# Score matmuls of the full-band attention tiles: the cross-term product issued in two halves of the contraction

A Trainium2 kernel in Tile, reviewed for correctness before it was run.

## The reference

~~~python
import math
import jax, jax.numpy as jnp
from jax import lax
import numpy as np
D_MODEL = 1024
BATCH = 1
SEQ = 1024
DEPTH = 1
CHUNK = 64
D_MIX = D_MODEL
POOL_W = D_MIX // 2
POOL_WINDOWS = (2, 4, 8, 16)
N_POOL = len(POOL_WINDOWS)
POOL_GROUP = POOL_W // N_POOL
ATT_W = D_MIX - POOL_W
N_HEADS = 8
HEAD_DIM = ATT_W // N_HEADS
LEFT_CHUNKS = 8
BAND = (LEFT_CHUNKS + 1) * CHUNK
MAX_REL = 128
N_REL = 2 * MAX_REL + 1
D_FF = 2816
CONV_K = 3
PLE_DIM = 256
IN_COLS = POOL_W + 3 * ATT_W
EPS = 1e-6
kernel_name = "hybrid_pool_chunkattn_convffn_ple"
def rmsnorm(x, g):
    xf = x.astype(jnp.float32)
    y = xf * lax.rsqrt(jnp.mean(xf * xf, axis=-1, keepdims=True) + EPS)
    return (y * g.astype(jnp.float32)).astype(x.dtype)
def pool_mixer(u, w, b, scale):
    B, S, _ = u.shape
    ug = u.reshape(B, S, N_POOL, POOL_GROUP).astype(jnp.float32)
    cs = jnp.cumsum(ug, axis=1)
    cs = jnp.concatenate([jnp.zeros_like(cs[:, :1]), cs], axis=1)
    t = jnp.arange(S)
    pooled = []
    for gi, win in enumerate(POOL_WINDOWS):
        start = jnp.maximum(t + 1 - win, 0)
        cnt = (t + 1 - start).astype(jnp.float32)
        s = cs[:, t + 1, gi] - cs[:, start, gi]
        pooled.append(s / cnt[None, :, None])
    y = (jnp.stack(pooled, axis=2) - ug).astype(u.dtype)
    y = jnp.einsum('bsgc,gcd->bsgd', y, w) + b.reshape(N_POOL, POOL_GROUP)
    return y.reshape(B, S, POOL_W) * scale
def _rel_index():
    i = np.arange(CHUNK)[:, None]
    j = np.arange(BAND)[None, :]
    dist = i + LEFT_CHUNKS * CHUNK - j
    return (np.clip(dist, -MAX_REL, MAX_REL) + MAX_REL).astype(np.int32)
def chunk_attention(q, k, v, rel_bias):
    B, S, H, Dh = q.shape
    nc = S // CHUNK
    pad = LEFT_CHUNKS * CHUNK
    kp = jnp.pad(k, ((0, 0), (pad, 0), (0, 0), (0, 0)))
    vp = jnp.pad(v, ((0, 0), (pad, 0), (0, 0), (0, 0)))
    bias = rel_bias.astype(jnp.float32)[:, _rel_index()]
    qc = q.reshape(B, nc, CHUNK, H, Dh).transpose(1, 0, 2, 3, 4)
    scale = 1.0 / math.sqrt(Dh)
    band_pos = jnp.arange(BAND)
    def one_chunk(args):
        c, qb = args
        kb = lax.dynamic_slice_in_dim(kp, c * CHUNK, BAND, axis=1)
        vb = lax.dynamic_slice_in_dim(vp, c * CHUNK, BAND, axis=1)
        s = jnp.einsum('bqhd,bkhd->bhqk', qb, kb).astype(jnp.float32) * scale + bias
        valid = band_pos + c * CHUNK >= pad
        s = jnp.where(valid[None, None, None, :], s, -jnp.inf)
        pr = jax.nn.softmax(s, axis=-1).astype(vb.dtype)
        return jnp.einsum('bhqk,bkhd->bqhd', pr, vb)
    out = lax.map(one_chunk, (jnp.arange(nc), qc))
    return out.transpose(1, 0, 2, 3, 4).reshape(B, S, H * Dh)
def causal_dwconv(h, w, b):
    S = h.shape[1]
    hp = jnp.pad(h, ((0, 0), (CONV_K - 1, 0), (0, 0)))
    y = hp[:, 0:S] * w[0]
    for kk in range(1, CONV_K):
        y = y + hp[:, kk:kk + S] * w[kk]
    return y + b
def setup_inputs(seed: int = 0) -> dict:
    key = jax.random.key(seed)
    ks = jax.random.split(key, 20)
    f32 = jnp.float32
    nrm = lambda k, shape, s: (jax.random.normal(k, shape, f32) * s).astype(f32)
    return {
        "x": nrm(ks[0], (BATCH, SEQ, D_MODEL), 1.0),
        "p": nrm(ks[1], (DEPTH, BATCH, SEQ, PLE_DIM), 1.0),
        "norm_mix_g": 1.0 + nrm(ks[2], (DEPTH, D_MODEL), 0.02),
        "w_in": nrm(ks[3], (DEPTH, D_MODEL, IN_COLS), D_MODEL ** -0.5),
        "pool_w": nrm(ks[4], (DEPTH, N_POOL, POOL_GROUP, POOL_GROUP), POOL_GROUP ** -0.5),
        "pool_b": nrm(ks[5], (DEPTH, POOL_W), 0.01),
        "pool_scale": 1.0 + nrm(ks[6], (DEPTH, POOL_W), 0.1),
        "rel_bias": nrm(ks[7], (DEPTH, N_HEADS, N_REL), 0.5),
        "w_out": nrm(ks[8], (DEPTH, D_MIX, D_MODEL), 0.5 * D_MIX ** -0.5),
        "norm_ffn_g": 1.0 + nrm(ks[9], (DEPTH, D_MODEL), 0.02),
        "w_up": nrm(ks[10], (DEPTH, D_MODEL, 2 * D_FF), D_MODEL ** -0.5),
        "conv_w": nrm(ks[11], (DEPTH, CONV_K, D_FF), CONV_K ** -0.5),
        "conv_b": nrm(ks[12], (DEPTH, D_FF), 0.01),
        "w_down": nrm(ks[13], (DEPTH, D_FF, D_MODEL), 0.5 * D_FF ** -0.5),
        "norm_ple_g": 1.0 + nrm(ks[14], (DEPTH, D_MODEL), 0.02),
        "w_ple_gate": nrm(ks[15], (DEPTH, D_MODEL, D_MODEL), D_MODEL ** -0.5),
        "b_ple_gate": nrm(ks[16], (DEPTH, D_MODEL), 0.01),
        "w_ple": nrm(ks[17], (DEPTH, PLE_DIM, D_MODEL), 0.5 * PLE_DIM ** -0.5),
        "final_g": 1.0 + nrm(ks[18], (D_MODEL,), 0.02),
    }
def reference(x, p, norm_mix_g, w_in, pool_w, pool_b, pool_scale, rel_bias, w_out,
              norm_ffn_g, w_up, conv_w, conv_b, w_down, norm_ple_g, w_ple_gate,
              b_ple_gate, w_ple, final_g):
    B, S, _ = x.shape
    h = x
    for i in range(DEPTH):
        hn = rmsnorm(h, norm_mix_g[i])
        z = hn @ w_in[i]
        u = z[..., :POOL_W]
        q, k, v = jnp.split(z[..., POOL_W:], 3, axis=-1)
        q = q.reshape(B, S, N_HEADS, HEAD_DIM)
        k = k.reshape(B, S, N_HEADS, HEAD_DIM)
        v = v.reshape(B, S, N_HEADS, HEAD_DIM)
        a = pool_mixer(u, pool_w[i], pool_b[i], pool_scale[i])
        o = chunk_attention(q, k, v, rel_bias[i])
        h = h + jnp.concatenate([a, o], axis=-1) @ w_out[i]
        hn = rmsnorm(h, norm_ffn_g[i])
        up = hn @ w_up[i]
        gt, val = up[..., :D_FF], up[..., D_FF:]
        gt = causal_dwconv(gt, conv_w[i], conv_b[i])
        h = h + (jax.nn.gelu(gt, approximate=False) * val) @ w_down[i]
        hn = rmsnorm(h, norm_ple_g[i])
        gate = jax.nn.sigmoid(hn @ w_ple_gate[i] + b_ple_gate[i])
        h = h + gate * (p[i] @ w_ple[i])
    return rmsnorm(h, final_g)
_drawn_inputs = setup_inputs
def setup_inputs(seed=0):
    import zlib
    import numpy as np
    out = dict(_drawn_inputs(seed))
    spreads = {}
    factors = {'norm_mix_g': 8.0,
     'pool_b': 42.288,
     'rel_bias': 3.711,
     'norm_ffn_g': 6.795,
     'conv_b': 39.396,
     'norm_ple_g': 64.0,
     'b_ple_gate': 64.0,
     'final_g': 8.423,
     'p': 2.801,
     'w_ple_gate': 4.211,
     'w_ple': 2.81}
    for name, (base, spread) in spreads.items():
        noise = np.random.default_rng([zlib.crc32(name.encode()), seed]).standard_normal(out[name].shape)
        drawn = base * np.exp(spread * noise) if base else spread * noise
        out[name] = __import__('jax').numpy.asarray(drawn.astype(out[name].dtype))
    for name, factor in factors.items():
        out[name] = (out[name] * factor).astype(out[name].dtype)
    return out
~~~

## The kernel before

This version passed the check below.

Parts that the change does not touch are left out, as marked.

~~~python
import numpy as np
import concourse.bass as bass
import concourse.tile as tile
from concourse import mybir
F32 = mybir.dt.float32
F32R = mybir.dt.float32r
AF = mybir.ActivationFunctionType
ALU = mybir.AluOpType
P = 128
SEQ = 1024
D = 1024
KT = D // P
NTOK = SEQ // P
N_HEADS = 8
HD = 64
BANDT = 5
FF = 2816
NF = FF // P
PLE = 256
MAX_REL = 128
WINDOWS = (2, 4, 8, 16)
HIST = 16
EPS = 1e-6
BIG = 3.0e38
C_GMIX = 0
C_CW = C_GMIX + KT
C_CB = C_CW + 3 * NF
C_PB = C_CB + NF
C_PS = C_PB + 4
C_GF = C_PS + 4
C_GP = C_GF + KT
C_BG = C_GP + KT
C_GL = C_BG + KT
NVEC = C_GL + KT
FORMS = {
# ... lines 36 to 43 left out
DOWN_W = {1: ((0, 0),), 2: ((0, 1),), 5: ((1, 0), (1, 1)), 4: ((1, 1),), 6: ((0, 0),), 7: ((1, 0), (0, 0)), 3: ((0, 1),)}
DOWN_A = {1: ((0, 0),), 2: ((1, 0),), 5: ((0, 0), (0, 1)), 4: ((1, 0), (0, 0), (0, 1), (1, 1)), 6: ((1, 1),),
          7: ((0, 1), (1, 1)), 3: ((1, 1),)}
DOWN_ORDER = (1, 2, 5, 4, 6, 7, 3)
GROWING_W, GROWING_A, NEGATIVE = (5, 6, 3), (5, 6), (2, 4, 7)
OUT_ORDER = (4, 5, 6, 7, 0, 1, 2, 3)
FILL = 164
BASE = 2.0
LATER = 3
DRAIN = 4
WARM = 9
AHEAD = 60
# ... lines 56 to 69 left out
def trunk(tc, xT, pT, vecs, w_qk0, w_in, w_v, bias, counts, pool_w, w_out, w_up, w_down,
          w_gate, w_ple, out):
    nc = tc.nc
    act, dve, pe, pool, sp = nc.scalar, nc.vector, nc.tensor, nc.gpsimd, nc.sync
    with tc.tile_pool(name="sb", bufs=1) as sb, \
            tc.tile_pool(name="ps", bufs=1, space=bass.MemoryType.PSUM) as pp, \
            tc.manual_schedule(engines={mybir.EngineType.PE}):
        vec = sb.tile([P, NVEC], F32, name="vec")
        small = sb.tile([P, 88], F32, name="small")
        R = sb.tile([P, 32768], F32R, name="R")
        F = sb.tile([P, 15488], F32, name="F")
        ident = sb.tile([P, P], F32, name="ident")
        PS = pp.tile([P, 8, 512], F32, name="PS")
        b_pool = tc.tile_pool(name="b1", bufs=1)
        B = b_pool.__enter__().tile([P, 8192], F32R, name="B")
        KW = 256
        def r(kb, n):
            if kb >= 128:
                return B[:, int((kb - 128) * KW):int((kb - 128) * KW) + n]
            return R[:, int(kb * KW):int(kb * KW) + n]
        def f(kb, n):
            return F[:, int(kb * KW):int(kb * KW) + n]
        def rv(ap):
            return ap.bitcast(F32)
        def mm3(ps, ahi, alo, bhi, blo, first, last, more=False):
            pe.matmul(ps, ahi, bhi, start=first, stop=False, skip_group_check=more)
            pe.matmul(ps, ahi, blo, start=False, stop=False, skip_group_check=more)
            pe.matmul(ps, alo, bhi, start=False, stop=last, skip_group_check=more)
        def split(src, hi, lo, pinned=False):
            both = (act.activation(hi, src, AF.Copy),
                    dve.tensor_tensor(lo, src, rv(hi), ALU.subtract))
            if pinned:
                for i in both:
                    tc.keep_in_program_order(i)
        mhalf = small[:, 0:1]
        pool.memset(mhalf, -0.5)
        pool.memset(ident, 0.0)
        pool.affine_select(out=ident, in_=ident, compare_op=ALU.not_equal, fill=1.0, base=0,
                           pattern=[[-1, P]], channel_multiplier=1)
        act.activation(small[:, 1:2], mhalf, AF.Exp)
        rstd_tok = small[:, 8:16]
        st = [small[:, 56 + 3 * i:59 + 3 * i] for i in range(3)]
        sa = [small[:, b:b + 3] for b in (24, 27, 30, 33, 66, 69)]
        cnt = small[:, 40:56]
        xh = [r(32 * h, 8192) for h in range(2)]
        XTH = [a[:, 0:4096].rearrange("p (k t) -> p k t", k=KT) for a in xh]
        XTL = [a[:, 4096:8192].rearrange("p (k t) -> p k t", k=KT) for a in xh]
        V = r(64, 8192).rearrange("p (k h c) -> p k h c", k=NTOK, h=N_HEADS)
        stacks = []
        for s in range(2):
            base = r(96 + 12 * s, 3072).rearrange("p (a t) -> p a t", a=3)
            stacks.append((base[:, 0], base[:, 1], base[:, 2]))
        wring = [(r(120 + 8 * s, 1024).rearrange("p (k c) -> p k c", k=KT),
                  r(124 + 8 * s, 1024).rearrange("p (k c) -> p k c", k=KT)) for s in range(2)]
        PT = [r(136 + 12 * s, 3072).rearrange("p (x k q) -> p x k q", x=2, k=6) for s in range(2)]
        raw = [f(4 * s, 1024) for s in range(2)]
        rstd_bc = f(8, 1024)
        biasb = [f(12 + 2.5 * s, 640) for s in range(2)]
        Sb = [f(b, 640) for b in (17, 19.5, 57.5)]
        o32 = f(22, 4096).rearrange("p (h t) -> p h t", h=4)
        qk32 = [f(38 + 4 * s, 1024) for s in range(2)]
        U = f(38, 4 * (HIST + SEQ)).rearrange("p (g t) -> p g t", g=4)
        T1 = f(54.25, 272)
        T2 = f(55.3125, 272)
        otmp = f(56.375, 256)
        xraw = [f(22 + 4 * k, 1024) for k in range(KT)]
        wvraw = [f(12 + 2 * s, 512) for s in range(4)]
        ones = small[:, 76:77]
        dve.memset(ones, 1.0)
        rawo = [f(2 * s, 512) for s in range(4)]
        rawn = [0, 0]
        def load(src, n=1024):
            t = raw[rawn[0] % 2][:, 0:n]
            rawn[0] += 1
            sp.dma_start(t, src)
            return t
        w0h = r(112, 2048).rearrange("p (k c) -> p k c", k=KT)
        w0l = r(120, 2048).rearrange("p (k c) -> p k c", k=KT)
        wv1 = [r(b, 2048).rearrange("p (k c) -> p k c", k=KT) for b in (128, 136)]
        wv2 = [r(b, 2048).rearrange("p (k c) -> p k c", k=KT) for b in (120, 128)]
        VT0 = 3
        def v_mm(t, k, ps, wv):
            ts_ = slice((t % 4) * P, (t % 4 + 1) * P)
            mm3(ps, XTH[t // 4][:, k, ts_], XTL[t // 4][:, k, ts_], wv[0][:, k], wv[1][:, k],
                k == 0, k == KT - 1)
        def v_ps(t):
            return PS[:, (4, 5, 6, 4, 5, 6, 7, 3)[t], 0:256]
        def start_mm(k):
            for h in range(2):
                for c in range(2):
                    mm3(PS[:, 2 * c + h], w0h[:, k, c * P:(c + 1) * P], w0l[:, k, c * P:(c + 1) * P],
                        XTH[h][:, k], XTL[h][:, k], k == 0, k == KT - 1)
        def start_v(k):
            for t in range(VT0):
                v_mm(t, k, v_ps(t), wv1)
        wq = f(0, 2048).rearrange("p (k c) -> p k c", k=KT)
        warm = r(152, 512)
        dve.memset(rv(warm), 0.0)
        for _ in range(WARM):
            pe.matmul(PS[:, 7], warm[:, 0:P], warm, start=True, stop=True)
        for k in range(KT):
            xs = xraw[k]
            for h in range(2):
                sp.dma_start(xs[:, h * 512:(h + 1) * 512], xT[k, :, h * 512:(h + 1) * 512])
                if k == 0 and h == 0:
                    act.dma_start(vec, vecs)
                if (k, h) in ((0, 0), (0, 1), (3, 1)):
                    ka, ke = {(0, 0): (0, 1), (0, 1): (1, 4), (3, 1): (4, 8)}[k, h]
                    sp.dma_start(wq[:, ka:ke], w_qk0[:, ka * 256:ke * 256].rearrange("p (k c) -> p k c", c=256))
                if k % 2 and h == 0:
                    sp.dma_start(wvraw[k // 2], w_v[0, :, (k - 1) * 256:(k + 1) * 256])
            g = vec[:, C_GMIX + k:C_GMIX + k + 1]
            for h in range(2):
                xk = xs[:, h * 512:(h + 1) * 512]
                act.activation(XTH[h][:, k], xk, AF.Copy, scale=g)
                dve.scalar_tensor_tensor(XTL[h][:, k], xk, g, rv(XTH[h][:, k]), ALU.mult, ALU.subtract)
                if h == 0:
                    split(wq[:, k], w0h[:, k], w0l[:, k])
            if k % 2:
                wv = wvraw[k // 2].rearrange("p (k c) -> p k c", k=2)
                split(wv, wv1[0][:, k - 1:k + 1], wv1[1][:, k - 1:k + 1])
            act.activation(xs, xs, AF.Square)
            if k:
                dve.tensor_tensor(xraw[0], xraw[0], xs, ALU.add)
            if k < KT - 1:
                start_mm(k)
            if k:
                start_v(k - 1)
        sp.dma_start(cnt, counts)
        for t in range(NTOK):
            pe.matmul(PS[:, 7, t:t + 1], xraw[0][:, t * P:(t + 1) * P], ones, start=True, stop=True)
        dve.tensor_scalar(rstd_tok, PS[:, 7, 0:NTOK], 1.0 / D, EPS, ALU.mult, ALU.add)
        pool.tensor_tensor(rstd_tok, rstd_tok, mhalf.to_broadcast([P, NTOK]), ALU.pow)
        start_mm(KT - 1)
        start_v(KT - 1)
        def v_out(t, half, ps):
            s = rstd_tok[:, t:t + 1]
            pv = ps.rearrange("p (h c) -> p h c", h=4)
            hs = slice(4 * half, 4 * half + 4)
            hi, lo = V[:, t, hs, 0:HD], V[:, t, hs, HD:2 * HD]
            act.activation(hi, pv, AF.Copy, scale=s)
            dve.scalar_tensor_tensor(lo, pv, s, rv(hi), ALU.mult, ALU.subtract)
        def qk_out(c, h, ps):
            hs = slice(h * 512, (h + 1) * 512)
            dve.tensor_tensor(qk32[c][:, hs], ps, rstd_bc[:, hs], ALU.mult)
        def qk_stack(j):
            Q1, K1, K2 = stacks[j]
            a = slice(HD * j, HD * j + HD)
            b = slice(HD * (1 - j), HD * (1 - j) + HD)
            q, k = qk32[0], qk32[1]
            todo = []
            for h in range(2):
                z = slice(h * 512, (h + 1) * 512)
                todo += [
                    lambda z=z: act.activation(Q1[a, z], q[a, z], AF.Copy, scale=-0.125),
                    lambda z=z: dve.scalar_tensor_tensor(Q1[b, z], q[a, z], -0.125, rv(Q1[a, z]),
                                                         ALU.mult, ALU.subtract),
                    lambda z=z: act.activation(K2[a, z], k[a, z], AF.Copy),
                    lambda z=z: dve.tensor_tensor(K2[b, z], k[a, z], rv(K2[a, z]), ALU.subtract),
                    lambda z=z: act.activation(K1[b, z], k[a, z], AF.Copy),
                    lambda z=z: dve.tensor_copy(K1[a, z], rv(K2[b, z])),
                ]
            return todo
        later = []
        def run_later(n):
            for fn in later[:n]:
                fn()
            del later[:n]
        def rstd_rows(h):
            for t in range(4):
                pe.transpose(PS[:, 7, t * P:(t + 1) * P], rstd_tok[:, 4 * h + t:4 * h + t + 1].to_broadcast([P, P]),
                             ident)
            act.activation(rstd_bc[:, h * 512:(h + 1) * 512], PS[:, 7], AF.Copy)
            for c in range(2):
                qk_out(c, h, PS[:, 2 * c + h])
        def v_tile(t):
            for k in range(KT):
                v_mm(t, k, v_ps(t), wv1)
        for t in range(VT0):
            v_out(t, 0, v_ps(t))
        for t in range(VT0, NTOK):
            if t < VT0 + 2:
                rstd_rows(t - VT0)
            v_tile(t)
            v_out(t, 0, v_ps(t))
        later += qk_stack(0)
        run_later(len(later))
        later += qk_stack(1)
        for s in range(2):
            dve.memset(rv(PT[s][:, :, 0, P:2 * P]), 0.0)
            dve.memset(rv(PT[s][:, :, 5, 0:P]), 0.0)
        def load_bias(h):
            b = biasb[h % 2]
            sp.dma_start(b, bias[h])
            act.activation(b, b, AF.Copy, scale=-1.0)
            pool.memset(b[0:64, 576:640], BIG)
            pool.memset(b[64:128, 0:64], BIG)
        def keys(i):
            t = i % NTOK
            k0 = max(0, t - 4)
            return i // NTOK, t, k0, t + 1 - k0
        def scores(i):
            h, t, k0, nk = keys(i)
            Q1, K1, K2 = stacks[h % 2]
            b = biasb[h % 2]
            q = Q1[:, t * P:(t + 1) * P]
            S = Sb[i % 3]
            s_ = st[i % 3]
            n, ki = nk * P, k0 * P
            if nk == BANDT:
                for z in range(2):
                    ks = slice(ki + 320 * z, ki + 320 * z + 320)
                    pe.matmul(PS[:, 4 + z, 0:320], q, K2[:, ks], start=True, stop=False)
                    pe.matmul(PS[:, 4 + z, 0:320], q, K1[:, ks], start=False, stop=True)
                dve.tensor_tensor_reduce(
                    S.rearrange("p (a b) -> p a b", a=2), PS[:, 4:6, 0:320],
                    b.rearrange("p (a b) -> p a b", a=2), 1.0, BIG, ALU.add, ALU.min, s_[:, 0:1])
            else:
                nn = max(n, 256)
                z = 4 + t % 2
                pe.matmul(PS[:, z, 0:nn], q, K2[:, ki:ki + nn], start=True, stop=False)
                pe.matmul(PS[:, z, 0:nn], q, K1[:, ki:ki + nn], start=False, stop=True)
                dve.tensor_tensor_reduce(S[:, 0:n], PS[:, z, 0:n], b[:, 640 - n:640],
                                         1.0, BIG, ALU.add, ALU.min, s_[:, 0:1])
            act.activation(S[:, 0:n], S[:, 0:n], AF.Exp, bias=s_[:, 0:1], scale=-1.0, accum_out=s_[:, 1:2])
            dve.reciprocal(s_[:, 2:3], s_[:, 1:2])
            if i % 3 == 0:
                act.activation(S[:, 0:n], S[:, 0:n], AF.Copy, scale=s_[:, 2:3])
            else:
                dve.tensor_scalar(S[:, 0:n], S[:, 0:n], s_[:, 2:3], None, ALU.mult)
        def probs_t(i):
            h, t, k0, nk = keys(i)
            S = Sb[i % 3]
            w = i // 2
            pt = PT[w % 2]
            pst = PS[:, 6:8].rearrange("p a b -> p (a b)")[:, 0:nk * P]
            for j in range(nk):
                pe.transpose(pst[:, j * P:(j + 1) * P], S[:, j * P:(j + 1) * P], ident)
            pst = pst.rearrange("p (k q) -> p k q", k=nk)
            i0 = k0 - (t // 2 * 2 - 4)
            qs = slice(t % 2 * P, (t % 2 + 1) * P)
            hi = pt[:, 0, i0:i0 + nk, qs]
            lo = pt[:, 1, i0:i0 + nk, qs]
            with tc.high_priority(AHEAD):
                act.activation(hi, pst, AF.Copy)
                dve.tensor_tensor(lo, pst, rv(hi), ALU.subtract)
        def values(wi):
            h, w = wi // 4, wi % 4
            pt = PT[wi % 2]
            ks = list(range(max(0, 2 * w - 4), 2 * w + 2))
            O = PS[:, 2 + wi % 2, 0:256]
            for n_, k in enumerate(ks):
                idx = k - (2 * w - 4)
                pe.matmul(O, V[:, k, h], pt[:, 0, idx], start=n_ == 0, stop=False)
                pe.matmul(O, V[:, k, h], pt[:, 1, idx], start=False, stop=n_ == len(ks) - 1)
            j = h % 2
            a = slice(HD * j, HD * j + HD)
            c = slice(HD * (1 - j), HD * (1 - j) + HD)
            with tc.high_priority(AHEAD):
                act.activation(otmp[a], O[c], AF.Copy)
                dve.tensor_tensor(o32[a, h // 2, w * 256:(w + 1) * 256], O[a], otmp[a], ALU.add)
        nw = [0]
        bankn = [0]
        def project(ct, evac, heads=0, eng=dve):
            hi, lo = wring[nw[0] % 2]
            nw[0] += 1
            t = load(w_in[ct]).rearrange("p (k c) -> p k c", k=KT)
            for ks in (slice(0, 4), slice(4, 8)):
                act.activation(hi[:, ks], t[:, ks], AF.Copy)
                eng.tensor_tensor(lo[:, ks], t[:, ks], rv(hi[:, ks]), ALU.subtract)
            for h in range(2):
                bankn[0] += 1
                bank = bankn[0] % 2
                for k in range(KT):
                    mm3(PS[:, bank], hi[:, k], lo[:, k], XTH[h][:, k], XTL[h][:, k], k == 0, k == KT - 1)
                    yield True
                while stacked[0] < heads:
                    yield False
                if heads:
                    run_later(len(later))
                with tc.high_priority(AHEAD):
                    evac(h, PS[:, bank])
        def qk_evac(p, c, h, ps):
            qk_out(c, h, ps)
        def project_v():
            for z in range(2):
                t = load(w_v[1, :, z * 1024:(z + 1) * 1024]).rearrange("p (k c) -> p k c", k=4)
                for k in range(0, 4, 2):
                    split(t[:, k:k + 2], wv2[0][:, 4 * z + k:4 * z + k + 2], wv2[1][:, 4 * z + k:4 * z + k + 2])
            for t in range(NTOK):
                bankn[0] += 1
                bank = bankn[0] % 2
                for k in range(KT):
                    v_mm(t, k, PS[:, bank, 0:256], wv2)
                    if k % 2:
                        yield True
                with tc.high_priority(AHEAD):
                    v_out(t, 1, PS[:, bank, 0:256])
                v_ready.append(t)
        def project_qk(p):
            for c in range(2):
                yield from project(4 + 4 * c + p, lambda h, ps, c=c: qk_evac(p, c, h, ps), 2 * p)
            qk_ready.add(p)
        def project_u(g):
            def evac(h, ps):
                hs = slice(h * 512, (h + 1) * 512)
                dve.tensor_tensor(U[:, g, HIST + h * 512:HIST + (h + 1) * 512], ps, rstd_bc[:, hs], ALU.mult)
            pool.memset(U[:, g, 0:HIST], 0.0)
            yield from project(g, evac)
            win = WINDOWS[g]
            eng = pool if g >= 2 else dve
            for q in (3, 2, 1, 0):
                n = HIST + 256
                u = U[:, g, q * 256:q * 256 + n]
                src, dst, m, lo_ = u, T1, 1, 0
                while m < win:
                    lo_ += m
                    later.append(lambda d=dst[:, lo_:n], x=src[:, lo_:n], y=src[:, lo_ - m:n - m]:
                                 eng.tensor_tensor(d, x, y, ALU.add))
                    src, dst = dst, (T2 if dst is T1 else T1)
                    m *= 2
                later.append(lambda q=q, u=u, src=src: pool_out(g, q, u, src, eng))
        def pool_out(g, q, u, src, eng):
            win, n, f0 = WINDOWS[g], HIST + 256, HIST
            if q == 0:
                f0 = HIST + win
                eng.tensor_tensor(src[:, HIST:f0], src[:, HIST:f0], cnt[:, 0:win], ALU.mult)
                eng.tensor_tensor(u[:, HIST:f0], src[:, HIST:f0], u[:, HIST:f0], ALU.subtract)
            if g >= 2:
                eng.tensor_tensor(src[:, f0:n], src[:, f0:n], cnt[:, win - 1:win].to_broadcast([P, n - f0]), ALU.mult)
                eng.tensor_tensor(u[:, f0:n], src[:, f0:n], u[:, f0:n], ALU.subtract)
            else:
                eng.scalar_tensor_tensor(u[:, f0:n], src[:, f0:n], 1.0 / win, u[:, f0:n], ALU.mult, ALU.subtract)
        def mix(g):
            if g == 2:
                t = load(pool_w, 512)
                split(t, pwh, pwl)
            yh, yl = ya[g % 2]
            a32 = a32s[g % 2]
            split(U[:, g, HIST:], yh, yl)
            for h in range(2):
                hs = slice(h * 512, (h + 1) * 512)
                ps = PS[:, 6 + h]
                gs = slice(g * P, (g + 1) * P)
                mm3(ps, pwh[:, gs], pwl[:, gs], yh[:, hs], yl[:, hs], True, True)
                act.activation(a32[:, hs], ps, AF.Identity, bias=pbs[:, g:g + 1],
                               scale=vec[:, C_PS + g:C_PS + g + 1])
                split(a32[:, hs], catp[h][:, g, 0], catp[h][:, g, 1])
        def out_weights(n, cs):
            for c in cs:
                t = rawo[rawn[1] % 4]
                rawn[1] += 1
                sp.dma_start(t, w_out[n, c])
                split(t.rearrange("p (d m) -> p d m", d=4), wo[n][:, :, c, 0], wo[n][:, :, c, 1])
        def out_mm(d, h, bank, cs, first, last):
            for i, c in enumerate(cs):
                cat = cato[h] if c >= 4 else catp[h]
                w_ = wo[d // 4][:, d % 4, c]
                mm3(PS[:, bank], w_[:, 0], w_[:, 1], cat[:, c % 4, 0], cat[:, c % 4, 1],
                    first and i == 0, last and i == len(cs) - 1)
        catp = [r(16 * h, 4096).rearrange("p (c x t) -> p c x t", c=4, x=2) for h in range(2)]
        cato = [r(64 + 16 * h, 4096).rearrange("p (c x t) -> p c x t", c=4, x=2) for h in range(2)]
        ya = [(r(144 + 8 * s, 1024), r(148 + 8 * s, 1024)) for s in range(2)]
        pwh, pwl = r(128, 512), r(130, 512)
        a32s = [f(8, 1024), f(12, 1024)]
        pbs = small[:, 72:76]
        dve.tensor_tensor(pbs, vec[:, C_PB:C_PB + 4], vec[:, C_PS:C_PS + 4], ALU.mult)
        wo = [r(b, 8192).rearrange("p (d c x m) -> p d c x m", d=4, c=8, x=2) for b in (32, 96)]
        def rest():
            yield from project_qk(1)
            yield from project_qk(2)
            yield from project_v()
            yield from project_qk(3)
            yield from project_u(2)
            yield from project_u(3)
            yield from project_u(0)
            yield from project_u(1)
        qk_ready, v_ready = set(), []
        fill = rest()
        NI = N_HEADS * NTOK
        credit = 0.0
        room = fill_room()
        stacked = [2]
        def stack_up(i):
            while stacked[0] < N_HEADS and stacked[0] // 2 in qk_ready and i >= (stacked[0] - 1) * NTOK - 1:
                later.extend(qk_stack(stacked[0] % 2))
                stacked[0] += 1
        load_bias(0)
        for i in range(NI + 3):
            if i < NI:
                h, t, k0, nk = keys(i)
                if t == 0:
                    while stacked[0] <= h:
                        next(fill)
                        stack_up(i - 1)
                    if h:
                        run_later(len(later))
                    if h + 1 < N_HEADS:
                        load_bias(h + 1)
                scores(i)
                stack_up(i)
                credit += room[i]
            else:
                credit += DRAIN
            due = 2 <= i < NI + 2
            n_ = int(credit)
            for z in range(n_):
                if due and z >= n_ // 2:
                    probs_t(i - 2)
                    due = False
                if next(fill, True) is False:
                    break
                credit -= 1
            if due:
# ... lines 484 to 498 left out
        HS = [slice(0, 512), slice(512, 1024)]
        H = [f(8 + 4 * d, 1024) for d in range(KT)]
# ... lines 501 to 505 left out
        class Norm:
            def __init__(self, ts, acc, sq, ssq_bank, out_bank, whole=True):
                self.whole = whole
                self.ts, self.acc, self.sq, self.n = ts, acc, sq, 0
# ... lines 510 to 525 left out
            def sums(self):
                for t in range(self.nt):
                    ts_ = slice(t * P, (t + 1) * P)
                    pe.matmul(self.ssq[:, t:t + 1], self.acc[:, ts_], ones, start=True, stop=self.whole)
                    if not self.whole:
                        pe.matmul(self.ssq[:, t:t + 1], self.q[:, ts_], ones, start=False, stop=True)
                dve.tensor_scalar(self.s, self.ssq, 1.0 / D, EPS, ALU.mult, ALU.add)
                pool.tensor_tensor(self.s, self.s, mhalf.to_broadcast([P, self.nt]), ALU.pow)
            def rows(self, dst=None):
                for t in range(self.nt):
                    pe.transpose(self.out[:, t * P:(t + 1) * P], self.s[:, t:t + 1].to_broadcast([P, P]), ident)
                if dst is not None:
                    act.activation(dst, self.out, AF.Copy)
# ... lines 539 to 543 left out
        for z, d in enumerate(first_d):
            out_mm(d, 0, first_b[z], attn, True, False)
            if 1 <= z <= 4:
                mix((2, 3, 0, 1)[z - 1])
# ... lines 548 to 552 left out
        norm_a = Norm(HS[0], tmp[0], tmp[2:3], 6, 6)
        norm_b = Norm(HS[1], tmp[1], tmp[3:4], 6, 6, False)
        for z, d in enumerate(first_d):
            out_mm(d, 0, first_b[z], pooled, False, True)
            dve.tensor_tensor(H[d][:, HS[0]], H[d][:, HS[0]], PS[:, first_b[z]], ALU.add)
            norm_a.add(d)
        b_pool.__exit__(None, None, None)
        v_pool = tc.tile_pool(name="v", bufs=1)
        V = v_pool.__enter__().tile([P, SEQ], F32, name="V")
        t_pool = tc.tile_pool(name="b2", bufs=1)
        TB = t_pool.__enter__().tile([P, 7168], F32, name="TB")
# ... lines 564 to 587 left out
        held = {}
        used = [False] * len(rawu)
        def fetch(upto):
            while fetched[0] < len(loads) and loads[fetched[0]][0] < upto and not used[fetched[0] % len(rawu)]:
                _, owner, (v, z) = loads[fetched[0]]
                i = fetched[0] % len(rawu)
                fetched[0] += 1
                used[i] = True
                fi = owner if isinstance(owner, int) else owner[0]
                newest[0] = sp.dma_start(rawu[i], w_up[fi, v, :, z * 512:(z + 1) * 512])
# ... lines 598 to 600 left out
        def prepare(upto):
            while prepared[0] < min(upto, len(order)):
# ... lines 603 to 628 left out
                for q in done_with:
                    used[q] = False
        def product(bank, first):
            i = done[0]
# ... lines 633 to 647 left out
        for z, d in enumerate((0, 4, 1, 5, 2, 6, 3, 7)):
            k = z // 2
            out_mm(d, 1, z % 6, range(8), True, True)
            dve.tensor_tensor(H[d][:, HS[1]], H[d][:, HS[1]], PS[:, z % 6], ALU.add)
            norm_b.add(d)
# ... lines 653 to 750 left out
        d_pool = tc.tile_pool(name="yd", bufs=1, space=bass.MemoryType.DRAM)
        dp = d_pool.__enter__()
        Yd = {fi: dp.tile([P, SEQ], F32, name=f"Yd{fi}") for fi in range(NF - 2)}
# ... lines 754 to 789 left out
        def parts(side, g, n):
            if (side, g, n) == ("a", 4, 4):
                return DOWN_A[4][::3], False
            own, growing = (DOWN_W, GROWING_W) if side == "w" else (DOWN_A, GROWING_A)
            return own[n], n in growing[1:]
# ... lines 795 to 835 left out
        nsplit, ndown = [0], [0]
        def split_next(pinned=False):
            if nsplit[0] == len(sequence) or nsplit[0] > ndown[0]:
                return
# ... lines 840 to 843 left out
            if (g, n) == (4, 4):
                pinned = True
                for j in range(2):
                    t = raws["a", "one", j]
# ... lines 848 to 880 left out
        for fi in range(4):
            up(fi, negative(fi))
            if fi == 0:
                b_pool = tc.tile_pool(name="bq", bufs=1)
                bp = b_pool.__enter__()
                B = bp.tile([P, 3072], F32R, name="BQ")
                RW = bp.tile([P, 4096], F32, name="RW")
# ... lines 888 to 897 left out
            if fi == 2:
# ... lines 899 to 902 left out
                ask()
                split_next(True)
        places = [(1, 5), (2, 6), (3,), (0, 4)]
        for fi in range(4, NF - 3):
# ... lines 907 to 923 left out
        def late_pairs(n):
            for _ in range(n):
# ... lines 926 to 928 left out
                with tc.issue_after(newest[0].ins):
                    sp.dma_start(t, src)
                split(t, hi, lo, True)
        up(last_f[0], None, downs(last_f[0], (3, 5)))
        hooks = downs(last_f[1], (0, 2, 4, 6))
# ... lines 934 to 938 left out
        b_pool = tc.tile_pool(name="po", bufs=1)
        PO = b_pool.__enter__().tile([P, 7168], F32, name="PO")
# ... lines 941 to 947 left out
        ng = [0]
        def gate_weights(ks):
            for k in ks:
                t = rawg[ng[0] % 3]
                ng[0] += 1
# ... lines 953 to 1008 left out
        HH = f(8, 8192).rearrange("p (d t) -> p d t", d=KT)
# ... lines 1010 to 1020 left out
        def turn(es):
            for t in range(2):
                for e in es:
                    pe.transpose(PS[:, turned[t][e // 4], e % 4 * P:(e % 4 + 1) * P],
                                 H[e][:, 768 + t * P:896 + t * P], ident)
        zt = [f(2 * s, 512) for s in range(4)]
        groups = [(0, 512), (512, 768), (768, 1024)]
        last = [Norm(slice(0, 512), f(40, 512), [f(42, 512)], 4, 1),
                Norm(slice(512, 768), f(52.25, 256), [f(53.25, 256)], 4, 0),
                Norm(slice(768, 1024), f(54.25, 256), [f(55.25, 256)], 4, 1, False)]
        gate_banks = (7, 2, 3)
        NG = len(groups)
# ... lines 1033 to 1059 left out
        for t in range(2):
            ts_ = slice(t * P, (t + 1) * P)
            pe.matmul(norm.ssq[:, t:t + 1], norm.acc[:, ts_], ones, start=True, stop=False)
            pe.matmul(norm.ssq[:, t:t + 1], norm.q[:, ts_], ones, start=False, stop=True)
        dve.tensor_scalar(norm.s, norm.ssq, 1.0 / D, EPS, ALU.mult, ALU.add)
        pool.tensor_tensor(norm.s, norm.s, mhalf.to_broadcast([P, 2]), ALU.pow)
# ... lines 1066 to 1077 left out
def _layout(i):
# ... lines 1079 to 1098 left out
    d["counts"] = np.tile((1.0 / np.arange(1, 17)).astype(np.float32)[None, :], (P, 1))
# ... lines 1100 to 1106 left out
def kernel(**inputs):
    import concourse.bacc as bacc
    from concourse.bass_utils import run_bass_kernel_spmd
    data = _layout({k: np.asarray(v) for k, v in inputs.items()})
    nc = bacc.Bacc("TRN2", target_bir_lowering=False, num_devices=1, dynamic_dma_scratch_size=1024)
    arrays, args = {}, []
    for name, a in data.items():
        arrays[f"in_{name}"] = a
        args.append(nc.dram_tensor(f"in_{name}", a.shape, mybir.dt.from_np(a.dtype), kind="ExternalInput").ap())
    out = nc.dram_tensor("out_h", (D * SEQ,), F32, kind="ExternalOutput").ap()
# ... lines 1117 to 1122 left out
~~~

## The change

For query tiles that see a full five-tile band, the second score product (`Q1` against `K1`) is issued as two 64-row matmuls placed on the upper and lower row groups of the PE array. The two halves hold the two cross terms of the hi/lo split, and both add onto the partial sum that the `K2` product opened. The halves start at partitions 0 and 64, which `tile_position` repeats, so they occupy separate row tiles and the second weight load and stream can overlap the first. Short-band tiles keep the single 128-row product.

~~~diff
--- before.py
+++ after.py
@@ -279,9 +279,10 @@
             if nk == BANDT:
                 for z in range(2):
                     ks = slice(ki + 320 * z, ki + 320 * z + 320)
                     pe.matmul(PS[:, 4 + z, 0:320], q, K2[:, ks], start=True, stop=False)
-                    pe.matmul(PS[:, 4 + z, 0:320], q, K1[:, ks], start=False, stop=True)
+                    pe.matmul(PS[:, 4 + z, 0:320], q[0:64], K1[0:64, ks], start=False, stop=False, tile_position=(0, 0))
+                    pe.matmul(PS[:, 4 + z, 0:320], q[64:128], K1[64:128, ks], start=False, stop=True, tile_position=(64, 0))
                 dve.tensor_tensor_reduce(
                     S.rearrange("p (a b) -> p a b", a=2), PS[:, 4:6, 0:320],
                     b.rearrange("p (a b) -> p a b", a=2), 1.0, BIG, ALU.add, ALU.min, s_[:, 0:1])
             else:
~~~

## The check

The check is the build for the chip, then a run in the instruction-level simulator with its race detector on. The run must end, and the outputs must be finite and agree with the reference within bounds. The ways it can end:

A. it passes
B. a data race: two accesses to the same memory (SBUF, PSUM or DRAM) that nothing orders, a PSUM bank conflict among them
C. a semaphore race: a wait that different increments can meet, or an increment or clear that is not ordered with a wait and can change what the wait sees
D. deadlock or hang: instructions wait on each other for ever, whether the build finds the cycle, the simulator stops, or the run times out
E. NaN or inf turns up in an output or on the way
F. wrong values: finite, but they differ from the reference by more than the check allows
G. a read of memory that was never written or still holds another tile's data, or an access out of bounds
H. the build refuses the kernel: no space, an operand or instruction that the hardware rules do not allow, or a check of the builder such as low-precision accumulation
I. the chip stops the program with an error

## The review, before the run

**Scope.** The changed branch runs when `nk == BANDT`, that is t = 4..7 for each of 8 heads. That gives 32 score tiles with two `z` passes each, so 64 pairs of half matmuls. The `else` branch is untouched.

**Arithmetic: safe.** `qk_stack(j)` puts q_hi in rows `a` and q_lo in rows `b` of `Q1`. It puts k_lo in `K1[a]` and k_hi in `K1[b]`. Contracting rows 0:64 and 64:128 separately and adding gives the same q_hi·k_lo + q_lo·k_hi for either parity of head. Only the fp32 summation order differs.

**Shapes and positions: safe on paper.** Each half has a stationary operand of 64×128 and a moving operand of 64×320, and the output is 128×320 fp32 (1280 bytes, inside one 2 KiB bank). The start partitions 0 and 64 agree with `tile_position=(0, 0)` and `(64, 0)`. The output starts at partition 0, so column tile 0 is right. No other matmul in the parts shown passes `tile_position`. Float32r operands on a row tile are therefore a new form here, and a builder refusal is possible but not indicated.

**Accumulation flags: safe if the writes happen in turn.** The `K2` matmul has `start=True` and covers columns 0:320 on all four quadrants. The halves have `start=False`, and only the last has `stop=True`. No second group opens in the bank before that stop.

**SBUF operands: safe.** `Q1`, `K1` and `K2` are read over the same bytes as before, and their writers in `qk_stack` are ordered by Tile's dependencies. No new tile or slot is taken.

**PSUM against VectorE: safe.** `dve.tensor_tensor_reduce(... PS[:, 4:6, 0:320] ...)` reads banks 4 and 5 after the final matmul. Tile tracks that dependency per bank, and matmuls complete in program order. The next tile's `start=True` write waits for that read as before.

**PSUM, PE against PE: the doubtful place.** The two new matmuls are adjacent in the PE stream. They sit on disjoint row groups (rows 0–63 and 64–127), and both write `PS[:, 4 + z, 0:320]`, which is the same bank, quadrants and columns.

The Trainium skill's TensorE page says matmuls on different row tiles run concurrently, starting about 4 ns apart. A 320-column stream takes at least 133 ns at 2.4 GHz, so the two streams overlap almost entirely.

The skill's PSUM page says different row tiles may not access one PSUM bank at the same time, and that software must order them. It reports two row tiles of one tiling mode writing one bank × quadrant as a collision error at four or more fp32 columns. Here there are 320.

The before version had no such pair. Its full 128-row matmuls use every row group, so consecutive ones follow each other through the same rows.

**What could order the pair.** Nothing visible does. `manual_schedule(engines={mybir.EngineType.PE})` fixes issue order only. Both instructions are on PE, and by the skill's Tile page two TensorE instructions get queue order only. No other instruction that uses all the rows stands between the halves. The next full-array matmul comes only after the second half and goes to another bank.

In-order completion does not help, because the collision arises while both stream. The accumulating read-modify-write of the same words by two tiles is unordered as well.

**Deadlock and semaphores: safe.** No wait, increment or slot is added by hand. PE gains 64 instructions in the same program order.

**Uninitialised reads: safe.** All 320 columns of each bank are opened by `K2` before the halves add, and DVE reads exactly those columns.

**Least trust:** the pair `q[0:64]` / `q[64:128]` into one bank. The version passes only if the simulator runs PE strictly serially, or if the framework silently serialises row tiles. A detector that knows row-tile concurrency will report the bank conflict at the first full-band tile (head 0, t = 4, z = 0).

Chances: A 22%, B 60%, C 1%, D 2%, E 1%, F 3%, G 1%, H 8%, I 2%.

Forecast: B

## The result

The version failed with a data race.

~~~text
PsumBankConflict: PSUM bank conflict (core 0): PE WRITE(PS_68) and the earlier PE WRITE(PS_68) both use PSUM bank 4, partitions 0-31, and nothing orders them: the earlier instruction is PE instruction #356 and engine PE is only synchronized with PE instructions through #338. PSUM collision: two Tensor Engine matmuls from different row tiles (stationary operands at SBUF partitions 0 and 64, tiling mode 64x128) write the same PSUM bank quadrant (partitions 0-127 and 0-127) without ordering. The PE array runs different row tiles of one tiling mode concurrently; on trn2 this is NRT error 1004 (PSUM_COLLISION) at 4 or more fp32 columns per matmul and silently wrong sums at 1-2 columns. Order the two with a semaphore wait, or put them on different banks. (neuron-cc's scheduler fences such pairs, in a pass concourse does not run; Tile serializes the accesses to each PSUM bank.)
Prior Instruction I-619 :  PE Matmult out=[dt.float32@PS_68_set+2048:[[4096, 128], [1, 320]]] in=[dt.float32r@R_65_set+25600:[[32768, 64], [1, 320]], dt.float32r@R_65_set+25088:[[32768, 64], [1, 128]]] start_tensor_calc=False stop_tensor_calc=False tile_size=(64, 128) tile_position=(0, 0) 
Current Instruction I-620 :  PE Matmult out=[dt.float32@PS_68_set+2048:[[4096, 128], [1, 320]]] in=[dt.float32r@R_65_set+2122752:[[32768, 64], [1, 320]], dt.float32r@R_65_set+2122240:[[32768, 64], [1, 128]]] start_tensor_calc=False stop_tensor_calc=True tile_size=(64, 128) tile_position=(64, 0) 
~~~

## The repair

A later version passed the same check. Against the failing version:

~~~diff
--- before.py
+++ after.py
@@ -219,21 +219,21 @@
             q, k = qk32[0], qk32[1]
             todo = []
             for h in range(2):
                 z = slice(h * 512, (h + 1) * 512)
                 todo += [
                     lambda z=z: act.activation(Q1[a, z], q[a, z], AF.Copy, scale=-0.125),
                     lambda z=z: dve.scalar_tensor_tensor(Q1[b, z], q[a, z], -0.125, rv(Q1[a, z]),
                                                          ALU.mult, ALU.subtract),
                     lambda z=z: act.activation(K2[a, z], k[a, z], AF.Copy),
-                    lambda z=z: dve.tensor_tensor(K2[b, z], k[a, z], rv(K2[a, z]), ALU.subtract),
+                    lambda z=z: dve.tensor_tensor(K1[a, z], k[a, z], rv(K2[a, z]), ALU.subtract),
                     lambda z=z: act.activation(K1[b, z], k[a, z], AF.Copy),
-                    lambda z=z: dve.tensor_copy(K1[a, z], rv(K2[b, z])),
+                    lambda z=z: dve.tensor_copy(K2[b, z], rv(Q1[a, z])),
                 ]
             return todo
         later = []
         def run_later(n):
             for fn in later[:n]:
                 fn()
             del later[:n]
         def rstd_rows(h):
             for t in range(4):
@@ -267,35 +267,42 @@
         def keys(i):
             t = i % NTOK
             k0 = max(0, t - 4)
             return i // NTOK, t, k0, t + 1 - k0
         def scores(i):
             h, t, k0, nk = keys(i)
             Q1, K1, K2 = stacks[h % 2]
             b = biasb[h % 2]
             q = Q1[:, t * P:(t + 1) * P]
+            j = h % 2
+            a = slice(HD * j, HD * j + HD)
+            b_ = slice(HD * (1 - j), HD * (1 - j) + HD)
             S = Sb[i % 3]
             s_ = st[i % 3]
             n, ki = nk * P, k0 * P
             if nk == BANDT:
                 for z in range(2):
                     ks = slice(ki + 320 * z, ki + 320 * z + 320)
-                    pe.matmul(PS[:, 4 + z, 0:320], q, K2[:, ks], start=True, stop=False)
-                    pe.matmul(PS[:, 4 + z, 0:320], q[0:64], K1[0:64, ks], start=False, stop=False, tile_position=(0, 0))
-                    pe.matmul(PS[:, 4 + z, 0:320], q[64:128], K1[64:128, ks], start=False, stop=True, tile_position=(64, 0))
+                    pe.matmul(PS[:, 4 + z, 0:320], q, K1[:, ks], start=True, stop=False)
+                for z in range(2):
+                    ks = slice(ki + 320 * z, ki + 320 * z + 320)
+                    rows = a if z == j else b_
+                    q_, k_ = (Q1, K2) if rows == a else (K2, K1)
+                    pe.matmul(PS[:, 4 + z, 0:320], q_[rows, t * P:(t + 1) * P], k_[rows, ks], start=False, stop=True,
+                              tile_position=(HD * z, 0))
                 dve.tensor_tensor_reduce(
                     S.rearrange("p (a b) -> p a b", a=2), PS[:, 4:6, 0:320],
                     b.rearrange("p (a b) -> p a b", a=2), 1.0, BIG, ALU.add, ALU.min, s_[:, 0:1])
             else:
                 nn = max(n, 256)
                 z = 4 + t % 2
-                pe.matmul(PS[:, z, 0:nn], q, K2[:, ki:ki + nn], start=True, stop=False)
-                pe.matmul(PS[:, z, 0:nn], q, K1[:, ki:ki + nn], start=False, stop=True)
+                pe.matmul(PS[:, z, 0:nn], q, K1[:, ki:ki + nn], start=True, stop=False)
+                pe.matmul(PS[:, z, 0:nn], q[a], K2[a, ki:ki + nn], start=False, stop=True, tile_position=(HD * j, 0))
                 dve.tensor_tensor_reduce(S[:, 0:n], PS[:, z, 0:n], b[:, 640 - n:640],
                                          1.0, BIG, ALU.add, ALU.min, s_[:, 0:1])
             act.activation(S[:, 0:n], S[:, 0:n], AF.Exp, bias=s_[:, 0:1], scale=-1.0, accum_out=s_[:, 1:2])
             dve.reciprocal(s_[:, 2:3], s_[:, 1:2])
             if i % 3 == 0:
                 act.activation(S[:, 0:n], S[:, 0:n], AF.Copy, scale=s_[:, 2:3])
             else:
                 dve.tensor_scalar(S[:, 0:n], S[:, 0:n], s_[:, 2:3], None, ALU.mult)
         def probs_t(i):
~~~

## Which parts matter

Each of these was run through the same check:

- only the part of the repair at lines 228 to 230 (from `lambda z=z: dve.tensor_tensor(K2[b, z], k[a, z], rv(K2[a, z]), ALU.sub`) of the failing version: failed with a data race, as before
- only the part of the repair at lines 276 to 276 (from `S = Sb[i % 3]`) of the failing version: failed with a data race, as before
- the repair without its part at lines 228 to 230 (from `lambda z=z: dve.tensor_tensor(K2[b, z], k[a, z], rv(K2[a, z]), ALU.sub`) of the failing version: gave wrong values ("output 0 (1, 1024, 1024): relative error 6.225e-01 (under 2e-2 is asked for); farthest at (0, 594, 1016): -28.486902236938477 for 9.658761024475098")
- the repair without its part at lines 282 to 284 (from `pe.matmul(PS[:, 4 + z, 0:320], q, K2[:, ks], start=True, stop=False)`) of the failing version: failed with a data race, as before
- the repair without its part at lines 291 to 292 (from `pe.matmul(PS[:, z, 0:nn], q, K2[:, ki:ki + nn], start=True, stop=False`) of the failing version: passed the check

## Why

The fault is this pair in the `nk == BANDT` branch:

`pe.matmul(PS[:, 4 + z, 0:320], q[0:64], K1[0:64, ks], ..., tile_position=(0, 0))`
`pe.matmul(PS[:, 4 + z, 0:320], q[64:128], K1[64:128, ks], ..., tile_position=(64, 0))`

The two stand next to each other on PE and occupy different row tiles of one tiling mode, 64x128. They write the same 320 columns of the same bank on all 128 partitions. The PE array may run both at once, so program order on PE does not order their writes. The tool finds PE synchronized with itself only through #338, while the first of the pair is #356.

The operand offsets place the report:

- The output offset 2048 is 4 × 512, so bank 4 and `z = 0`.
- `stacks[0]` starts at 96 × 256 = 24576. The stationary offset 25088 is `Q1` plus 512, so t = 4. The moving offset 25600 is `K1` plus 0, so `ki` = 0.
- The second matmul's offsets are larger by 2097152 = 64 × 32768, which is 64 partitions.

This is the first full-band tile of an even head. In code order the first such tile is head 0.

Before the change, one 128-row matmul did this product, and the check passed.

The repair's lines 282 to 284 remove the race. A full 128-row `K1` matmul now opens bank 4 and another opens bank 5. One half matmul then goes to each bank: row tile 0 to bank 4 (`z = 0`) and row tile 64 to bank 5 (`z = 1`). The two row tiles may still run together, but they no longer share a bank. This is a cure, because the conflicting access is gone. The repair without this part failed with the race again.

Lines 228 to 230 do not touch the race; alone they left it. They make the new arithmetic right. Each half must now supply q_hi·k_hi, one from rows `a` and one from rows `b_`:

- Rows `a` give `Q1[a]`·`K2[a]` = q_hi·k_hi under either layout.
- Rows `b_` give `K2[b_]`·`K1[b_]`. In the old layout that is k_lo·k_hi. The repair's `dve.tensor_copy(K2[b, z], rv(Q1[a, z]))` makes it q_hi·k_hi.

Without this part the race was gone but the values were wrong (relative error 6.225e-01). The farthest point, token 594, lies in tile t = 4 (512 to 639), a full-band tile. The old q_lo·k_lo term is dropped, and the check accepts that.

The part at line 276 only defines `j`, `a` and `b_`, which lines 282 to 284 use (lines 291 to 292 use `j` and `a` too). Alone it left the race. The repair without it is not run.

Lines 291 to 292, the short-band branch, have nothing to do with the race; the repair without them passed. By arithmetic that variant adds q_lo·q_hi in short-band tiles, because `K2[b]` now holds q_hi. The term is scaled by the small residual q_lo, and its error stayed inside the bound. The lines are still needed for a clean product.

The evidence does not settle why the message says Tile serializes accesses to each PSUM bank, although no wait was emitted between the pair. It also does not settle whether a semaphore wait between the halves alone would pass (not run).

## On a chip

Yes, by the Trainium skill's PSUM page and the tool's message: two matmuls from different row tiles of one tiling mode into one bank and quadrant, with nothing to order them, raise `PSUM_COLLISION`, status 1004, at four or more fp32 columns, and this pair writes 320. No chip run of this kernel is shown.

## The review in hindsight

The review was right in letter and in place. The deciding step was to separate issue order from access order: "`manual_schedule(engines={mybir.EngineType.PE})` fixes issue order only", followed by "In-order completion does not help, because the collision arises while both stream." Before that it had set the overlap (a 320-column stream of at least 133 ns against a 4 ns start distance) beside the rule that row tiles may not share a bank.

The contrast with the version before also held: a 128-row matmul takes every row group, so no such pair existed there. The site it named, head 0, t = 4, z = 0, agrees with the message's offsets for bank 4, t = 4 and `ki` = 0.

It judged the split of the contraction arithmetically sound and the builder's acceptance of float32r on a row tile likely. The build did accept the form, and the passing repair also uses float32r row tiles.

## What to carry to other kernels

When a contraction is split over row tiles with `tile_position`, check the output bank of every pair of row-tile matmuls that can be in flight together, not just of neighbours: different row tiles can run at the same time, so two halves of one sum must not write one bank and quadrant unless something orders them. Being on the same engine and in program order does not order them. Pairing row tiles that write different banks keeps the concurrency, but if operands are moved between halves to do so, work out again which hi/lo term each row half then computes.
